# A change to a kernel

A Trainium2 kernel in Tile for eight cores. Each change is traced through the code before it is run; then its result is given, and at the end why.

## The inputs

From the reference program:

~~~python
D_MODEL = 2048
BATCH = 1
SEQ = 512
DEPTH = 1
CHUNK = 64
Q_BLOCK = 128
SSM_WIDTH = 1024
SSM_GROUP = 16
SSM_GROUPS = SSM_WIDTH // SSM_GROUP
SSM_STATE = 64
ATTN_WIDTH = 1024
N_HEADS = 8
HEAD_DIM = ATTN_WIDTH // N_HEADS // 2
V_DIM = 2 * HEAD_DIM
IN_WIDTH = SSM_WIDTH + 3 * ATTN_WIDTH + 2 * D_MODEL
_FF_RAW = -(-8 * D_MODEL // 3)
D_FF = -(-_FF_RAW // 256) * 256
N_BUCKETS = 32
MAX_DISTANCE = 128
RMS_EPS = 1e-6
SUBLN_EPS = 1e-5
kernel_name = "hybrid_s5_diffattn_gated_block"
~~~

The reference program's inputs, by name, type and shape, before any split over the cores:

~~~text
x: bfloat16 [1, 512, 2048]
norm1_w: bfloat16 [1, 2048]
w_in: bfloat16 [1, 2048, 8192]
lam_re: bfloat16 [1, 64, 64]
lam_im: bfloat16 [1, 64, 64]
log_step: bfloat16 [1, 64]
ssm_b_re: bfloat16 [1, 64, 64, 16]
ssm_b_im: bfloat16 [1, 64, 64, 16]
ssm_c_re: bfloat16 [1, 64, 16, 64]
ssm_c_im: bfloat16 [1, 64, 16, 64]
ssm_d: bfloat16 [1, 1024]
w_glu: bfloat16 [1, 1024, 1024]
b_glu: bfloat16 [1, 1024]
q_norm_w: bfloat16 [1, 64]
k_norm_w: bfloat16 [1, 64]
lambda_q1: bfloat16 [1, 64]
lambda_k1: bfloat16 [1, 64]
lambda_q2: bfloat16 [1, 64]
lambda_k2: bfloat16 [1, 64]
subln_w: bfloat16 [1, 128]
w_proj_ssm: bfloat16 [1, 1024, 2048]
w_proj_attn: bfloat16 [1, 1024, 2048]
w_out: bfloat16 [1, 2048, 2048]
rel_bias: bfloat16 [32, 8]
norm2_w: bfloat16 [1, 2048]
w_ffn_gate: bfloat16 [1, 2048, 5632]
w_ffn_up: bfloat16 [1, 2048, 5632]
w_ffn_down: bfloat16 [1, 5632, 2048]
~~~

## The kernel

This version passes the check below.

~~~python
import math
import ml_dtypes
import numpy as np
import concourse.bass as bass
from concourse import mybir
AF = mybir.ActivationFunctionType
ALU = mybir.AluOpType
AX = mybir.AxisListType
BF = mybir.dt.bfloat16
F32 = mybir.dt.float32
FH = mybir.dt.float16
GROUPS = [list(range(8))]
ALL = ("core_a", "core_b", "hbm")
MAGIC = float(1.5 * 2**23)
TWO_PI = 6.2831845
LAMBDA_INIT = 0.2
def input_shard_spec():
    return {
        "lam_re": (None, ALL, None),
        "lam_im": (None, ALL, None),
        "log_step": (None, ALL),
        "ssm_b_re": (None, ALL, None, None),
        "ssm_b_im": (None, ALL, None, None),
        "ssm_c_re": (None, ALL, None, None),
        "ssm_c_im": (None, ALL, None, None),
        "ssm_d": (None, ALL),
        "w_glu": (None, None, ALL),
        "b_glu": (None, ALL),
        "w_proj_ssm": (None, None, ALL),
        "w_proj_attn": (None, None, ALL),
        "w_out": (None, None, ALL),
        "rel_bias": (None, ALL),
        "w_ffn_gate": (None, None, ALL),
        "w_ffn_up": (None, None, ALL),
        "w_ffn_down": (None, None, ALL),
    }
def _bucket(rel):
    nb = 16
    ret = nb if rel > 0 else 0
    n = abs(rel)
    if n < 8:
        return ret + n
    return ret + min(15, 8 + int(math.floor(math.log(n / 8) / math.log(16) * 8 + 1e-9)))
def _consts():
    c = np.zeros((128, 520), np.float32)
    c[:, 0:128] = np.eye(128)
    c[:, 128:256] = 4.0 * np.arange(128)[None, :]
    c[:, 256:384] = np.kron(np.eye(4), np.ones((32, 32)))
    c[:, 384:389] = np.arange(5)[None, :]
    c[:, 392:520] = np.eye(128)[::-1]
    oh = np.zeros((32, 640), np.float32)
    for r in range(639):
        oh[_bucket(r - 511), r] = 1.0
    return c.astype(ml_dtypes.bfloat16), oh.astype(ml_dtypes.bfloat16)
def kernel(tc, ins, outs):
    nc = tc.nc
    V, S, G, T, SP = nc.vector, nc.scalar, nc.gpsimd, nc.tensor, nc.sync
    cnp, ohnp = _consts()
    cst_d = nc.inline_tensor(cnp, name="cst_tab")
    oh_d = nc.inline_tensor(ohnp, name="oh_tab")
    bias_d = nc.dram_tensor("bias_row", [1, 640], BF)
    pid_sp = SP.partition_id()
    ET = mybir.EngineType
    with (
        tc.sbuf_pool(name="wts", bufs=1) as wp,
        tc.sbuf_pool(name="mid", bufs=1) as mp,
        tc.psum_pool(name="ps", bufs=1) as pp,
    ):
        def mm(name, shape=(128, 512), dt=F32):
            return pp.tile(list(shape), dt, name=name, tag="mm", bufs=3)
        def pair(name, shape=(128, 2, 512), dt=F32):
            return pp.tile(list(shape), dt, name=name, tag="pair", bufs=2)
        def tp(name, shape=(128, 1024), dt=BF):
            return pp.tile(list(shape), dt, name=name, tag="tp", bufs=1)
        def W(shape, name, dt=BF):
            return wp.tile(list(shape), dt, name=name)
        def M(shape, name, dt=BF):
            return mp.tile(list(shape), dt, name=name)
        mG = [M([128, 8, 2, 256], f"mG{h}") for h in range(2)]
        x_ownT = M([128, 2, 512], "x_ownT")
        Wf = [W([128, 4, 1408], f"Wf{q}") for q in range(4)]
        early_cm = tc.sbuf_pool(name="early", bufs=1)
        ep = early_cm.__enter__()
        def E(shape, name, dt=BF, **kw):
            return ep.tile(list(shape), dt, name=name, **kw)
        def E8(shape, name, dt=BF):
            return ep.tile(list(shape), dt, name=name, tag="b8k", bufs=3)
        def E4(shape, name, dt=BF):
            return ep.tile(list(shape), dt, name=name, tag="b4k", bufs=1)
        def E2(shape, name, dt=F32):
            return ep.tile(list(shape), dt, name=name, tag="b2k", bufs=10)
        def E1(shape, name, dt=F32):
            return ep.tile(list(shape), dt, name=name, tag="b1k", bufs=8)
        tgate = E([128, 4, 512], "tgate")
        start_cm = tc.manual_schedule(engines={ET.SP, ET.Pool, ET.DVE, ET.Activation, ET.PE})
        start_cm.__enter__()
        xs = [E8([128, 2, 2048], f"xs{n}") for n in range(2)]
        xs = [xs[n // 2][:, n % 2] for n in range(4)]
        xv = ins["x"][0].rearrange("(n p) d -> p n d", p=128)
        cst = W([128, 520], "cst")
        w1r = E([16, 128], "w1r")
        oh = E2([32, 640], "oh", BF)
        relb = E([32, 1], "relb")
        SP.dma_start(out=xs[0], in_=xv[:, 0])
        SP.dma_start(out=cst[:], in_=cst_d[:, :])
        for n in range(1, 4):
            SP.dma_start(out=xs[n], in_=xv[:, n])
        S.dma_start(out=w1r[:], in_=ins["norm1_w"][0].rearrange("(k p) -> k p", p=128))
        G.dma_start(out=relb[:], in_=ins["rel_bias"][:, :])
        G.dma_start(out=oh[:], in_=oh_d[:, :])
        identb = cst[:, 0:128]
        kvec = cst[:, 128:256]
        mask32 = cst[:, 256:384]
        jvec = cst[:, 384:389]
        flipb = cst[:, 392:520]
        lam2 = E([128, 2, 4], "lam2")
        lst = E([128, 4], "lst")
        bin_ = E([128, 2, 4, 16], "bin_")
        cin = E([128, 2, 2, 64], "cin")
        for gl in range(2):
            S.dma_start(out=lst[gl * 64:gl * 64 + 64], in_=ins["log_step"][0].rearrange("(st gl) -> gl st", gl=2)[gl].partition_broadcast(64))
        for i, nm in enumerate(("lam_re", "lam_im")):
            G.dma_start(out=lam2[:, i], in_=ins[nm][0].rearrange("(st gl) s -> (gl s) st", gl=2))
        def bc_load(i):
            G.dma_start(out=bin_[:, i], in_=ins[("ssm_b_re", "ssm_b_im")[i]][0].rearrange("(st gl) s c -> (gl s) st c", gl=2))
            G.dma_start(out=cin[:, i, 0], in_=ins[("ssm_c_re", "ssm_c_im")[i]][0].rearrange("g c s -> (g c) s"))
        bc_load(0)
        bc_load(1)
        dcol = E([128, 1], "dcol")
        bglu = W([128, 1], "bglu")
        lam4 = E([128, 4, 64], "lam4")
        qkw = E([128, 2], "qkw")
        sublw = E([128, 1], "sublw")
        w2 = W([128, 2], "w2")
        xo = E2([128, 4, 256], "xo", BF)
        win = ins["w_in"][0]
        Wu = E4([128, 16, 128], "Wu")
        Wqkv = E([128, 16, 384], "Wqkv")
        Wgt = [E([128, 16, 256], f"Wgt{g}") for g in range(2)]
        Wgl = W([128, 8, 128], "Wgl")
        Wpa = W([128, 8, 256], "Wpa")
        Wps = W([128, 8, 256], "Wps")
        Wo = W([128, 16, 256], "Wo")
        def wcols(c0, n):
            return win[:, bass.ds(pid_sp * n + c0, n)].rearrange("(k p) c -> p k c", p=128)
        def col(t, nm):
            SP.dma_start(out=t, in_=ins[nm][0].rearrange("(p o) -> p o", o=1))
        SP.dma_start(out=Wu[:], in_=wcols(0, 128))
        col(dcol[:], "ssm_d")
        SP.dma_start(out=Wqkv[:, :, 0:128], in_=wcols(1024, 128))
        for d in range(2):
            col(qkw[d * 64:d * 64 + 64, 0:1], "q_norm_w")
        SP.dma_start(out=Wqkv[:, :, 128:256], in_=wcols(2048, 128))
        for d in range(2):
            col(qkw[d * 64:d * 64 + 64, 1:2], "k_norm_w")
        SP.dma_start(out=Wqkv[:, :, 256:384], in_=wcols(3072, 128))
        SP.dma_start(out=Wgt[0][:], in_=wcols(4096, 256))
        for i, nm in enumerate(("lambda_q1", "lambda_k1", "lambda_q2", "lambda_k2")):
            SP.dma_start(out=lam4[:, i], in_=ins[nm][0].partition_broadcast(128))
        onesf = W([128, 128], "onesf", F32)
        nhalf = W([128, 20], "nhalf", F32)
        w1f = W([128, 16], "w1f", F32)
        V.memset(onesf[:], 1.0)
        V.memset(nhalf[:, 0:16], -0.5)
        V.memset(nhalf[:, 16:20], -1.0)
        xTh = [E([128, 16, 256], f"xT{h}", FH) for h in range(2)]
        rb = E([128, 512], "rb", F32)
        rstd1 = E([128, 4], "rstd1", F32)
        ss1 = E([128, 8], "ss1", F32)
        def squares(n, a=True, v=True):
            if n == 0:
                dst = E2([128, 1024], "junk", BF)[:], E2([128, 1024], "junkv", BF)[:]
            else:
                dst = xs[n][:, 0:1024], xs[n][:, 1024:2048]
            if a:
                S.activation(dst[0], xs[n][:, 0:1024], AF.Square, scale=1.0 / math.sqrt(2048.0), accum_out=ss1[:, n:n + 1])
            if v:
                V.tensor_tensor_reduce(dst[1], xs[n][:, 1024:2048], xs[n][:, 1024:2048], 1.0 / 2048, 0.0, ALU.mult, ALU.add,
                                       accum_out=ss1[:, 4 + n:5 + n])
        ms4 = E([128, 4], "ms4", F32)
        mse = E([128, 4], "mse", F32)
        dgs = {}
        def stats():
            V.scalar_tensor_tensor(ms4[:], ss1[:, 0:4], 1e-6, ss1[:, 4:8], ALU.add, ALU.add)
            G.tensor_tensor(rstd1[:], ms4[:], nhalf[:, 0:4], ALU.pow)
            V.tensor_scalar(mse[:], ms4[:], 1e-6, None, ALU.mult)
        def diag(n):
            dgs[n] = E1([128, 128], f"dgx{n}", F32)
            V.tensor_scalar(dgs[n][:], identb, rstd1[:, n:n + 1], None, ALU.mult)
        def evac(eng, h, k, n, src):
            if eng is S:
                for z in range(n):
                    S.activation(xTh[h][:, k + z], src[:, z], AF.Copy, scale=w1f[:, k + z:k + z + 1])
            else:
                V.tensor_tensor(xTh[h][:, k:k + n], src, w1f[:, k:k + n].unsqueeze(2).to_broadcast([128, n, 256]), ALU.mult)
        def xpose(h):
            pts = [(mm if kg < 3 else pair)(f"xr{h}{kg}", (128, 4, 256), BF) for kg in range(4)]
            for i in range(2):
                if h == 0 and i == 1:
                    bias_row()
                for k in range(16):
                    T.transpose(pts[k // 4][:, k % 4, i * 128:(i + 1) * 128], xs[2 * h + i][:, k * 128:(k + 1) * 128], identb)
            for kg in range(4):
                evac((S, V)[kg % 2], h, kg * 4, 4, pts[kg][:])
        brow = E2([1, 640], "brow", BF)
        def bias_row():
            pw1 = tp("pw1", (128, 16), BF)
            T.transpose(pw1[:], w1r[:], identb[0:16, 0:16])
            V.tensor_copy(w1f[:], pw1[:])
            prb = pair("prb")
            T.matmul(prb[0:1, 0, :], relb[:], oh[:, 0:512], start=True, stop=True)
            T.matmul(prb[0:1, 1, 0:128], relb[:], oh[:, 512:640], start=True, stop=True)
            S.activation(brow[:], prb[0:1].rearrange("p a b -> p (a b)")[:, 0:640], AF.Copy)
            S.activation(dt_, lst[:], AF.Exp)
        identh = W([128, 128], "identh", FH)
        ident2 = W([128, 128], "ident2")
        Hb = E([128, 512], "Hb")
        Bj = E2([128, 4, 2, 4, 2, 16], "Bj", BF)
        Cj = E2([128, 4, 2, 4, 2, 16], "Cj", BF)
        Ck = E([128, 2, 4, 2, 16], "Ck")
        rho = E2([128, 4, 128], "rho", F32)
        def u_half(h):
            for k in range(16):
                T.matmul(pu[:, h * 256:(h + 1) * 256], Wu[:, k], xTh[h][:, k], start=(k == 0), stop=(k == 15))
        f = {}
        def sm(name, cols=4):
            f[name] = E([128, cols], "s_" + name, F32)
            return f[name][:]
        dt_ = sm("dt")
        for t in (Bj, Ck, Cj):
            V.memset(t[:], 0.0)
        pwm = tp("pwm", (128, 512), F32)
        for _ in range(6):
            T.matmul(pwm[:], Bj[:, 0, 0].rearrange("p s g c -> p (s g c)"), Bj[:].rearrange("p j r s g c -> p (j r s g c)")[:, 0:512], start=True, stop=True)
        squares(0)
        G.memset(Hb[64:128, 448:512], -1e30)
        xpose(0)
        lr, li, xx, ph, rr = sm("lr"), sm("li"), sm("xx"), sm("ph"), sm("rr")
        G.tensor_scalar(lr, lam2[:, 0], -1e-4, None, ALU.min)
        G.tensor_copy(li, lam2[:, 1])
        G.tensor_tensor(xx, lr, dt_, ALU.mult)
        G.tensor_tensor(ph, li, dt_, ALU.mult)
        G.tensor_scalar(ph, ph, 1.0 / (2 * math.pi), None, ALU.mult)
        G.tensor_scalar(rr, ph, MAGIC, MAGIC, ALU.add, ALU.subtract)
        G.tensor_tensor(ph, ph, rr, ALU.subtract)
        jx = E([128, 4, 5], "jx", F32)
        ang = E([128, 2, 4, 5], "ang", F32)
        jv = jvec.unsqueeze(1).to_broadcast([128, 4, 5])
        G.tensor_tensor(jx[:], xx.unsqueeze(2).to_broadcast([128, 4, 5]), jv, ALU.mult)
        G.tensor_tensor(ang[:, 0], ph.unsqueeze(2).to_broadcast([128, 4, 5]), jv, ALU.mult)
        G.tensor_scalar(ang[:, 1], ang[:, 0], 0.25, None, ALU.add)
        angr = E([128, 2, 4, 5], "angr", F32)
        G.tensor_scalar(angr[:], ang[:], MAGIC, MAGIC, ALU.add, ALU.subtract)
        G.tensor_tensor(ang[:], ang[:], angr[:], ALU.subtract)
        nr, t0, t1, den, fr, fi = sm("nr"), sm("t0"), sm("t1"), sm("den"), sm("fr"), sm("fi")
        G.tensor_tensor(t0, lr, lr, ALU.mult)
        G.tensor_tensor(t1, li, li, ALU.mult)
        G.tensor_tensor(den, t0, t1, ALU.add)
        G.tensor_tensor(den, den, nhalf[:, 16:20], ALU.pow)
        mag = E([128, 4, 5], "mag", F32)
        pu = tp("pu", (128, 512), F32)
        G.dma_start(out=bias_d[:, :], in_=brow[:])
        SP.dma_start(out=Hb[0:64], in_=bass.AP(bias_d, 0, [[1, 64], [1, 512]]))
        SP.dma_start(out=Hb[64:128, 0:448], in_=bass.AP(bias_d, 64, [[1, 64], [1, 448]]))
        SP.dma_start(out=Wgt[1][:], in_=wcols(6144, 256))
        col(sublw[:], "subln_w")
        col(bglu[:], "b_glu")
        SP.dma_start(out=w2[:], in_=ins["norm2_w"][0][bass.ds(pid_sp * 256, 256)].rearrange("(m p) -> p m", p=128))
        SP.dma_start(out=xo[:], in_=ins["x"][0][:, bass.ds(pid_sp * 256, 256)].rearrange("(n p) c -> p n c", p=128))
        SP.dma_start(out=Wgl[:], in_=ins["w_glu"][0].rearrange("(k p) c -> p k c", p=128))
        SP.dma_start(out=Wpa[:], in_=ins["w_proj_attn"][0].rearrange("(k p) c -> p k c", p=128))
        SP.dma_start(out=Wps[:], in_=ins["w_proj_ssm"][0].rearrange("(k p) c -> p k c", p=128))
        SP.dma_start(out=Wo[:], in_=ins["w_out"][0].rearrange("(k p) c -> p k c", p=128))
        def after(d, mark):
            if mark is not None:
                tc.add_manual_dep(d.ins, mark.ins.name, mybir.DependencyInfo(mybir.DependencyClass.Sync, mybir.DependencyReason.DATA), reason="load behind the exchange")
        def wf_load(q, part, mark=None):
            src = [ins[nm][0].rearrange("(k p) c -> p k c", p=128)[:, q * 4:q * 4 + 4] for nm in ("w_ffn_gate", "w_ffn_up")]
            if part == 0:
                after(SP.dma_start(out=Wf[q][:, :, 0:704], in_=src[0]), mark)
            else:
                after(SP.dma_start(out=Wf[q][:, :, 704:768], in_=src[1][:, :, 640:704]), mark)
                after(SP.dma_start(out=Wf[q][:, :, 768:1408], in_=src[1][:, :, 0:640]), mark)
        wf_load(0, 0)
        wf_load(0, 1)
        wf_load(1, 0)
        squares(1, a=False)
        S.activation(mag[:], jx[:], AF.Exp)
        th = sm("th")
        S.activation(th, xx, AF.Tanh, scale=0.5)
        sc = E([128, 2, 4, 5], "sc", F32)
        S.activation(sc[:], ang[:], AF.Sin, scale=TWO_PI)
        sh = sm("sh")
        S.activation(sh, ph, AF.Sin, scale=TWO_PI / 2)
        tang2 = E8([128, 2, 2, 4, 128], "tang2", F32)
        tang, tangr = tang2[:, 0], tang2[:, 1]
        def angles(sts):
            for st in sts:
                V.tensor_scalar(tang[:, 0, st], kvec, ph[:, st:st + 1], None, ALU.mult)
                V.tensor_scalar(tang[:, 1, st], kvec, ph[:, st:st + 1], 0.25, ALU.mult, ALU.add)
        angles((0, 1))
        xpose(1)
        er = E([128, 4, 5], "er", F32)
        ei = E([128, 4, 5], "ei", F32)
        G.tensor_tensor(er[:], mag[:], sc[:, 1], ALU.mult)
        G.tensor_tensor(ei[:], mag[:], sc[:, 0], ALU.mult)
        G.tensor_scalar(t0, mag[:, :, 1], 1.0, None, ALU.add)
        G.tensor_tensor(t0, t0, th, ALU.mult)
        G.tensor_tensor(t0, t0, sc[:, 1, :, 1], ALU.mult)
        G.tensor_tensor(t1, sh, sh, ALU.mult)
        G.tensor_scalar(t1, t1, -2.0, None, ALU.mult)
        G.tensor_tensor(nr, t1, t0, ALU.add)
        ni = ei[:, :, 1]
        G.tensor_tensor(t0, nr, lr, ALU.mult)
        G.tensor_tensor(t1, ni, li, ALU.mult)
        G.tensor_tensor(t0, t0, t1, ALU.add)
        G.tensor_tensor(fr, t0, den, ALU.mult)
        t2, t3 = sm("t2"), sm("t3")
        G.tensor_tensor(t2, ni, lr, ALU.mult)
        G.tensor_tensor(t3, nr, li, ALU.mult)
        G.tensor_tensor(t2, t2, t3, ALU.subtract)
        G.tensor_tensor(fi, t2, den, ALU.mult)
        bbr = E([128, 4, 16], "bbr", F32)
        bbi = E([128, 4, 16], "bbi", F32)
        u0 = E([128, 4, 16], "u0", F32)
        u1 = E([128, 4, 16], "u1", F32)
        frb = fr.unsqueeze(2).to_broadcast([128, 4, 16])
        fib = fi.unsqueeze(2).to_broadcast([128, 4, 16])
        G.tensor_tensor(u0[:], bin_[:, 0], frb, ALU.mult)
        G.tensor_tensor(u1[:], bin_[:, 1], fib, ALU.mult)
        G.tensor_tensor(bbr[:], u0[:], u1[:], ALU.subtract)
        G.tensor_tensor(u0[:], bin_[:, 1], frb, ALU.mult)
        G.tensor_tensor(u1[:], bin_[:, 0], fib, ALU.mult)
        G.tensor_tensor(bbi[:], u0[:], u1[:], ALU.add)
        G.tensor_copy(identh[:], identb)
        u_half(0)
        squares(2, a=False)
        squares(3, a=False)
        for n in range(1, 4):
            squares(n, v=False)
        V.tensor_copy(cin[:, :, 1], cin[:, :, 0])
        angles((2, 3))
        V.tensor_scalar(tangr, tang, MAGIC, MAGIC, ALU.add, ALU.subtract)
        stats()
        V.tensor_tensor(tang, tang, tangr, ALU.subtract)
        rot = E2([128, 2, 4, 128], "rot", BF)
        S.activation(rot[:], tang, AF.Sin, scale=TWO_PI)
        sn, cs = rot[:, 0], rot[:, 1]
        uT = E([128, 4, 128], "uT")
        ctf = E([128, 2, 4, 16], "ctf", F32)
        qv = tangr.rearrange("p a s k -> p (a s k)").rearrange("p (z j s c) -> p z j s c", z=4, j=4, s=4)
        qq = {t: [qv[:, z0 + z] for z in range(2)] for t, z0 in (("b", 0), ("c", 2))}
        def cmul(eng, dst, ar, ai, j0, neg, tag, ri):
            q0, q1 = qq[tag]
            def bc(e):
                return e[:, :, j0:j0 + 4].rearrange("p s j -> p j s").unsqueeze(3).to_broadcast([128, 4, 4, 16])
            def ab(a):
                return a.unsqueeze(1).to_broadcast([128, 4, 4, 16])
            if ri == 0:
                eng.tensor_tensor(q0, ab(ar), bc(er), ALU.mult)
                eng.tensor_tensor(q1, ab(ai), bc(ei), ALU.mult)
            else:
                eng.tensor_tensor(q0, ab(ar), bc(ei), ALU.mult)
                if neg:
                    eng.tensor_scalar(q0, q0, -1.0, None, ALU.mult)
                eng.tensor_tensor(q1, ab(ai), bc(er), ALU.mult)
            for gl in range(2):
                hp = slice(gl * 64, gl * 64 + 64)
                eng.tensor_tensor(dst[hp, :, ri, :, gl], q0[hp], q1[hp], ALU.subtract if (neg or ri == 0) else ALU.add)
        qT = E([128, 512], "qT", FH)
        kT = E([128, 512], "kT", FH)
        vt = E([128, 4, 128], "vt")
        oT = E([128, 512], "oT")
        pqs, rqs, qks, pvs = {}, {}, {}, []
        def v_mm(n):
            if not pvs:
                pvs.append(mm("pvv", (128, 4, 128)))
            for k in range(16):
                T.matmul(pvs[0][:, n], xTh[n // 2][:, k, (n % 2) * 128:(n % 2) * 128 + 128], Wqkv[:, k, 256:384], start=(k == 0), stop=(k == 15))
        def qkv_mm(n, k0, k1, c0=0, c1=256):
            if n not in pqs:
                pqs[n] = mm(f"pq{n}", (128, 256))
            for k in range(k0, k1):
                T.matmul(pqs[n][:, c0:c1], xTh[n // 2][:, k, (n % 2) * 128:(n % 2) * 128 + 128], Wqkv[:, k, c0:c1], start=(k == 0), stop=(k == 15))
        s4s, ptq = {}, {}
        def qkv_sq(n):
            s4s[n] = E([128, 4], f"s4{n}", F32)
            sq = E1([128, 4, 64], f"sq{n}", F32)
            for g in range(4):
                S.activation(sq[:, g], pqs[n][:, g * 64:(g + 1) * 64], AF.Square, accum_out=s4s[n][:, g:g + 1])
        def qkv_rs(n):
            s4 = s4s[n]
            G.tensor_scalar(s4[:], s4[:], 1.0 / 64, mse[:, n:n + 1], ALU.mult, ALU.add)
            rqs[n] = E([128, 4], f"rq{n}", F32)
            G.tensor_tensor(rqs[n][:], s4[:], nhalf[:, 0:4], ALU.pow)
        def v_out():
            for n in range(4):
                S.activation(vt[:, n], pvs[0][:, n], AF.Copy, scale=rstd1[:, n:n + 1])
        def qkv_norm(n):
            qk = E1([128, 4, 64], f"qk{n}", FH)
            V.tensor_tensor(qk[:], pqs[n][:, 0:256].rearrange("p (g d) -> p g d", g=4), rqs[n][:].unsqueeze(2).to_broadcast([128, 4, 64]), ALU.mult)
            qks[n] = qk
        def qkv_tr(n):
            ptq[n] = tp(f"pqk{n}", (128, 2, 128), FH)
            for i in range(2):
                T.transpose(ptq[n][:, i], qks[n][:, 2 * i:2 * i + 2].rearrange("p g d -> p (g d)"), identh[:])
        def qkv_out(n):
            S.activation(qT[:, n * 128:(n + 1) * 128], ptq[n][:, 0], AF.Copy)
            S.activation(kT[:, n * 128:(n + 1) * 128], ptq[n][:, 1], AF.Copy, scale=kscale)
        Ps, l2s, rls, Pds, ons = {}, {}, {}, {}, {}
        scs, mxs = {}, {}
        def at_scores(n):
            N = 128 * (n + 1)
            ps = pair(f"ps{n}")
            for m in range(2):
                hp = slice(64 * m, 64 * m + 64)
                T.matmul(ps[:, m, 0:N], flipb, Hb[:, 512 - N:512], start=True, stop=False)
                T.matmul(ps[:, m, 0:N], qT[hp, n * 128:(n + 1) * 128], kT[hp, 0:N], start=False, stop=True)
            scs[n] = ps
        def at_max(n):
            N = 128 * (n + 1)
            ps = scs[n]
            mx = E([128, 2], f"mx{n}", F32)
            V.tensor_reduce(mx[:], ps[:, :, 0:N], AX.X, ALU.max, negate=True)
            mxs[n] = mx
        def at_exp(n):
            N = 128 * (n + 1)
            ps, mx = scs[n], mxs[n]
            P = E2([128, 2, 512], f"P{n}", BF)
            l2 = E([128, 2], f"l2{n}", F32)
            for m in range(2):
                S.activation(P[:, m, 0:N], ps[:, m, 0:N], AF.Exp, bias=mx[:, m:m + 1], accum_out=l2[:, m:m + 1])
            Ps[n], l2s[n] = P, l2
        def at_diff(n):
            N = 128 * (n + 1)
            rl = E([128, 2], f"rl{n}", F32)
            V.reciprocal(rl[:], l2s[n][:])
            cc = E([128, 1], f"cc{n}", F32)
            V.scalar_tensor_tensor(cc[:], l2s[n][:, 0:1], nlam, rl[:, 1:2], ALU.mult, ALU.mult)
            Pd = E1([128, 512], f"Pd{n}", BF)
            V.scalar_tensor_tensor(Pd[:, 0:N], Ps[n][:, 1, 0:N], cc[:], Ps[n][:, 0, 0:N], ALU.mult, ALU.add)
            rls[n], Pds[n] = rl, Pd
        PTs, pos, ppt, sos, pt2s = {}, {}, {}, {}, {}
        def at_tr(n):
            ppt[n] = tp(f"ppt{n}", (128, 4, 128), BF)
            for b in range(n + 1):
                T.transpose(ppt[n][:, b], Pds[n][:, b * 128:(b + 1) * 128], identb)
        def at_pt(n):
            PTs[n] = E1([128, 4, 128], f"PT{n}", BF)
            return S.activation(PTs[n][:, 0:n + 1], ppt[n][:, 0:n + 1], AF.Copy)
        def at_pv(n):
            pos[n] = mm(f"po{n}", (128, 128))
            for b in range(n + 1):
                T.matmul(pos[n][:], PTs[n][:, b], vt[:, b], start=(b == 0), stop=(b == n))
        def at_sq(n):
            oj = E1([128, 128], f"oj{n}", F32)
            sos[n] = E([128, 1], f"so{n}", F32)
            return S.activation(oj[:], pos[n][:], AF.Square, scale=rls[n][:, 0:1], accum_out=sos[n][:])
        def at_rs(n):
            so = sos[n]
            G.tensor_scalar(so[:], so[:], 1.0 / 128, 1e-5, ALU.mult, ALU.add)
            G.tensor_tensor(so[:], so[:], nhalf[:, 0:1], ALU.pow)
        def at_nrm(n):
            ons[n] = E1([128, 128], f"on{n}", BF)
            return V.tensor_scalar(ons[n][:], pos[n][:], rls[n][:, 0:1], sos[n][:], ALU.mult, ALU.mult)
        def at_out(n):
            pt2s[n] = tp(f"pot{n}", (128, 128), BF)
            T.transpose(pt2s[n][:], ons[n][:], identb)
        def at_oT(n):
            return V.tensor_scalar(oT[:, n * 128:(n + 1) * 128], pt2s[n][:], subw, None, ALU.mult)
        def at_send(h):
            ah = slice(h * 256, h * 256 + 256)
            if c1 is None:
                open_c1()
            gather(c1, 1 + h, attnG[:, :, ah], oT[:, ah])
        pgs = {}
        def gate(h, g, k0=0, k1=16):
            ts = slice(h * 256, h * 256 + 256)
            if k0 == 0:
                pgs[h, g] = mm(f"pg{h}{g}", (128, 256))
            pg = pgs[h, g]
            for k in range(k0, k1):
                T.matmul(pg[:], Wgt[g // 2][:, k, (g % 2) * 128:(g % 2) * 128 + 128], xTh[h][:, k], start=(k == 0), stop=(k == 15))
        def gate_rb(h, g):
            V.tensor_tensor(pgs[h, g][:], pgs[h, g][:], rb[:, h * 256:h * 256 + 256], ALU.mult)
        def gate_tanh(h, g):
            return S.activation(tgate[:, g, h * 256:h * 256 + 256], pgs[h, g][:], AF.Tanh, scale=0.5)
        pxs = {}
        def pxo(m):
            pxs[m] = mm(f"pxo{m}", (128, 4, 128), BF)
            for n in range(4):
                T.transpose(pxs[m][:, n], xo[:, n, m * 128:(m + 1) * 128], identb)
        def pxo_out(m):
            S.activation(x_ownT[:, m], pxs[m][:].rearrange("p n t -> p (n t)"), AF.Copy)
        def uview(ap):
            return ap.rearrange("p (k i) -> p i k", i=4)
        u_half(1)
        pc = pair("pc", (128, 2, 128), BF)
        for i in range(2):
            T.transpose(pc[:, i], cin[:, i].rearrange("p d s -> p (d s)"), identb)
        qkv_mm(0, 0, 16, 0, 128)
        qkv_mm(1, 0, 16, 0, 128)
        for n in range(4):
            diag(n)
        kscale = sm("kscale", 1)
        V.tensor_tensor(kscale, qkw[:, 0:1], qkw[:, 1:2], ALU.mult)
        V.tensor_scalar(kscale, kscale, 0.125, None, ALU.mult)
        for gl in range(2):
            hp = slice(gl * 64, gl * 64 + 64)
            pcv = pc[hp].rearrange("p i (st gl c) -> p i st gl c", gl=2, c=16)
            V.tensor_copy(ctf[hp], pcv[:, :, :, gl])
            V.tensor_copy(Ck[hp, 0, :, gl], ctf[hp, 0])
            V.tensor_scalar(Ck[hp, 1, :, gl], ctf[hp, 1], -1.0, None, ALU.mult)
        cmul(G, Bj, bbr[:], bbi[:], 0, False, "b", 0)
        cmul(G, Cj, ctf[:, 0], ctf[:, 1], 1, True, "b", 0)
        cmul(V, Bj, bbr[:], bbi[:], 0, False, "c", 1)
        qkv_mm(2, 0, 16, 0, 128)
        prx = pair("prx", (128, 512))
        for n in range(4):
            T.matmul(prx[:, n * 128:(n + 1) * 128], onesf[:], dgs[n][:], start=True, stop=True)
        S.activation(rb[:], prx[:], AF.Copy)
        V.tensor_tensor(uT[:], uview(pu[:]), uview(rb[:]), ALU.mult)
        qkv_mm(0, 0, 16, 128, 256)
        qkv_sq(0)
        qkv_rs(0)
        qkv_mm(1, 0, 16, 128, 256)
        qkv_sq(1)
        qkv_rs(1)
        qkv_mm(2, 0, 16, 128, 256)
        BT = pb = pk = pbus = mts = vv = ww = rr4 = SS = py = g0 = g1 = yG = attnG = ygG = c1 = coll1 = k0 = None
        yg = E([128, 512], "yg")
        tg = E([128, 512], "tg")
        y2 = E([128, 512], "y2")
        Km = E([128, 4, 128], "Km")
        lt = E([128, 64], "lt", F32)
        ld = sm("ld", 2)
        nlam = sm("nlam", 1)
        subw = sm("subw", 1)
        dcf = sm("dcf", 1)
        w2f = W([128, 2], "w2f", F32)
        hb = E([128, 1], "hb", F32)
        def open_c1():
            nonlocal yG, attnG, ygG, c1, coll1
            yG = E8([128, 8, 512], "yG")
            attnG = E8([128, 8, 512], "attnG")
            ygG = E8([128, 8, 512], "ygG")
            coll1 = tc.collective(replica_groups=GROUPS, sems=7,
                                  shared_outs=[yG[:], attnG[:], ygG[:], mG[0][:], mG[1][:]])
            c1 = coll1.__enter__()
        def s_pb():
            nonlocal pb
            pb = tp("pb", (128, 4, 2, 128), BF)
            for j in range(4):
                for r in range(2):
                    T.transpose(pb[:, j, r], Bj[:, j, r].rearrange("p s g c -> p (s g c)"), identb)
        def s_bt():
            nonlocal BT
            BT = E2([128, 4, 2, 128], "BT", BF)
            S.activation(BT[:], pb[:], AF.Copy)
        def s_pk():
            nonlocal pk
            pk = pair("pk", (128, 4, 128), F32)
            for j in range(4):
                for st in range(4):
                    for r in range(2):
                        T.matmul(pk[:, j, st * 32:(st + 1) * 32], Bj[:, j, r].rearrange("p s g c -> p (s g c)"),
                                 Ck[:, r, st].rearrange("p g c -> p (g c)"), start=(r == 0), stop=(r == 1))
        def s_km():
            k0 = E2([128, 128], "k0")
            V.tensor_tensor(k0[:], pk[:, 0], mask32, ALU.mult)
            V.tensor_tensor(Km[:, 1:4], pk[:, 1:4], mask32.unsqueeze(1).to_broadcast([128, 3, 128]), ALU.mult)
            V.tensor_copy(dcf, dcol[:])
            V.scalar_tensor_tensor(Km[:, 0], identb, dcf, k0[:], ALU.mult, ALU.add)
        def s_lt():
            V.tensor_tensor_reduce(lt[:], lam4[:, 0], lam4[:, 1], 1.0, 0.0, ALU.mult, ALU.add, accum_out=ld[:, 0:1])
            V.tensor_tensor_reduce(lt[:], lam4[:, 2], lam4[:, 3], 1.0, 0.0, ALU.mult, ALU.add, accum_out=ld[:, 1:2])
        def s_ld():
            S.activation(ld, ld, AF.Exp)
        def s_nl():
            V.tensor_tensor(nlam, ld[:, 1:2], ld[:, 0:1], ALU.subtract)
            V.tensor_scalar(nlam, nlam, LAMBDA_INIT, None, ALU.subtract)
        def s_rho():
            G.tensor_copy(rho[:], mag[:, :, 4:5].to_broadcast([128, 4, 128]))
            G.memset(rho[:, :, 0:1], 0.0)
        def s_pbu():
            nonlocal pbus
            pbus = [pair(f"pbu{pr}") for pr in range(2)]
            for pr in range(2):
                for s2 in range(2):
                    st = pr * 2 + s2
                    rows = slice(32 * st, 32 * st + 32)
                    for r in range(2):
                        for i in range(4):
                            T.matmul(pbus[pr][:, s2, r * 128:(r + 1) * 128], BT[rows, 3 - i, r], uT[rows, i], start=(i == 0), stop=(i == 3))
        def alloc_v():
            nonlocal vv, mts
            if vv is None:
                va = E8([128, 2, 2, 4, 128], "va", F32)
                vb = E8([128, 2, 4, 2, 128], "vb", F32)
                vv = va[:, 0]
                mts = (va[:, 1].rearrange("p a (b c) t -> p (a b) c t", b=2), vb[:, 0])
        def mults(pr):
            alloc_v()
            ss = slice(pr * 2, pr * 2 + 2)
            br, bi = pbus[pr][:, :, 0:128], pbus[pr][:, :, 128:256]
            m = [mts[pr][:, z] for z in range(4)]
            V.tensor_tensor(m[0], br, cs[:, ss], ALU.mult)
            V.tensor_tensor(m[1], bi, sn[:, ss], ALU.mult)
            V.tensor_tensor(m[2], bi, cs[:, ss], ALU.mult)
            V.tensor_tensor(m[3], br, sn[:, ss], ALU.mult)
            V.tensor_tensor(vv[:, 0, ss], m[0], m[1], ALU.add)
        def vsub(pr):
            ss = slice(pr * 2, pr * 2 + 2)
            m = [mts[pr][:, z] for z in range(4)]
            G.tensor_tensor(vv[:, 1, ss], m[2], m[3], ALU.subtract)
        def s_sc0():
            nonlocal ww
            ww = E2([128, 2, 4, 128], "ww", BF)
            V.tensor_tensor_scan(ww[:, 0].rearrange("p s k -> p (s k)"), rho[:].rearrange("p s k -> p (s k)"),
                                 vv[:, 0].rearrange("p s k -> p (s k)"), 0.0, ALU.mult, ALU.add)
        def s_sc1():
            V.tensor_tensor_scan(ww[:, 1].rearrange("p s k -> p (s k)"), rho[:].rearrange("p s k -> p (s k)"),
                                 vv[:, 1].rearrange("p s k -> p (s k)"), 0.0, ALU.mult, ALU.add)
        def s_SS():
            nonlocal SS, rr4
            SS = E2([128, 2, 4, 128], "SS", BF)
            rr4 = E8([128, 4, 4, 128], "rr4")
            r0, r1, r2, r3 = (rr4[:, z] for z in range(4))
            V.tensor_tensor(r0, ww[:, 0], cs, ALU.mult)
            V.tensor_tensor(r1, ww[:, 1], sn, ALU.mult)
            V.tensor_tensor(SS[:, 0], r0, r1, ALU.subtract)
            V.tensor_tensor(r2, ww[:, 0], sn, ALU.mult)
            V.tensor_tensor(r3, ww[:, 1], cs, ALU.mult)
            V.tensor_tensor(SS[:, 1], r2, r3, ALU.add)
        def s_pyk():
            nonlocal py
            py = mm("py", (128, 4, 128))
            for j in range(4):
                T.matmul(py[:, j:4].rearrange("p i k -> p (i k)"), Km[:, j], uT[:, 0:4 - j].rearrange("p i k -> p (i k)"),
                         start=(j == 0), stop=False, skip_group_check=True)
        def s_pyc():
            for st in range(4):
                for i in range(4):
                    for r in range(2):
                        T.matmul(py[st * 32:(st + 1) * 32, i, 1:128], Cj[:, i, r, st].rearrange("p g c -> p (g c)"),
                                 SS[:, r, st, 0:127], start=False, stop=(r == 1 and i == 3), skip_group_check=True)
        def s_nl2():
            V.tensor_scalar(subw, sublw[:], 1.0 - LAMBDA_INIT, None, ALU.mult)
            V.tensor_copy(w2f[:], w2[:])
            V.tensor_scalar(hb[:], bglu[:], 0.5, None, ALU.mult)
        def s_g0a():
            nonlocal g0
            g0 = E2([128, 4, 128], "g0", F32)
            S.activation(g0[:], py[:], AF.Square)
        def s_g0d():
            V.tensor_scalar(g0[:], g0[:], 0.044715, 1.0, ALU.mult, ALU.add)
        def s_g1d():
            nonlocal g1
            g1 = E2([128, 4, 128], "g1", F32)
            V.tensor_tensor(g1[:], g0[:], py[:], ALU.mult)
        def s_g1a():
            S.activation(g1[:], g1[:], AF.Tanh, scale=math.sqrt(2.0 / math.pi))
        def s_y2():
            return V.scalar_tensor_tensor(y2[:].rearrange("p (k i) -> p i k", i=4), g1[:], 1.0, py[:], ALU.add, ALU.mult)
        def s_idn():
            G.tensor_scalar(ident2[:], identb, 2.0, None, ALU.mult)
        def gather(c, i, dst, src, pat="R p f -> S p R f", acq=None, sizes=None):
            inc = c.remote_dma_broadcast_einops(dst, src, remote_sem=c.sems[i], repeat=pat, sizes=sizes)
            c.wait_inc(c.sems[i], inc, acquire=[acq if acq is not None else dst])
        def s_gy():
            if c1 is None:
                open_c1()
            gather(c1, 0, yG[:], y2[:])
        pgl, pas, pzs, ams, mos = {}, {}, {}, {}, {}
        def glu_mm(h):
            ts = slice(h * 256, h * 256 + 256)
            pgl[h] = mm(f"pgl{h}", (128, 256))
            for k in range(8):
                T.matmul(pgl[h][:], Wgl[:, k], yG[:, k, ts], start=(k == 0), stop=(k == 7))
        def glu_act(h):
            S.activation(tg[:, h * 256:h * 256 + 256], pgl[h][:], AF.Tanh, scale=0.25, bias=hb[:])
        def glu_mul(h):
            ts = slice(h * 256, h * 256 + 256)
            return V.scalar_tensor_tensor(yg[:, ts], tg[:, ts], 1.0, y2[:, ts], ALU.add, ALU.mult)
        def glu_send(h):
            ts = slice(h * 256, h * 256 + 256)
            gather(c1, 3 + h, ygG[:, :, ts], yg[:, ts])
        def pa_mm(h, m):
            pas[h, m] = mm(f"pa{h}{m}", (128, 256))
            for k in range(8):
                T.matmul(pas[h, m][:], Wpa[:, k, m * 128:(m + 1) * 128], attnG[:, k, h * 256:h * 256 + 256], start=(k == 0), stop=(k == 7))
        def pa_mul(h, m):
            ams[h, m] = E1([128, 256], f"am{h}{m}", BF)
            return V.scalar_tensor_tensor(ams[h, m][:], tgate[:, 2 + m, h * 256:h * 256 + 256], 1.0, pas[h, m][:], ALU.add, ALU.mult)
        def pz_mm(h, m):
            pzs[h, m] = mm(f"pz{h}{m}", (128, 256))
            for k in range(8):
                T.matmul(pzs[h, m][:], Wps[:, k, m * 128:(m + 1) * 128], ygG[:, k, h * 256:h * 256 + 256], start=(k == 0), stop=(k == 7))
        def pz_mul(h, m):
            if h not in mos:
                mos[h] = E1([128, 2, 256], f"mo{h}", BF)
            bm = E1([128, 256], f"bm{h}{m}", F32)
            V.scalar_tensor_tensor(bm[:], tgate[:, m, h * 256:h * 256 + 256], 1.0, pzs[h, m][:], ALU.add, ALU.mult)
            V.scalar_tensor_tensor(mos[h][:, m], bm[:], 0.25, ams[h, m][:], ALU.mult, ALU.add)
        def mix_send(h):
            gather(c1, 5 + h, mG[h][:].rearrange("p r m f -> p r (m f)"), mos[h][:].rearrange("p m f -> p (m f)"))
        qkv_sq(2)
        s_lt()
        s_pb()
        s_pk()
        s_rho()
        s_bt()
        qkv_norm(1)
        s_km()
        qkv_mm(3, 0, 16)
        s_ld()
        cmul(G, Cj, ctf[:, 0], ctf[:, 1], 1, True, "b", 1)
        qkv_norm(0)
        s_nl()
        s_pbu()
        qkv_sq(3)
        v_mm(0)
        mults(0)
        v_mm(1)
        qkv_rs(3)
        mults(1)
        qkv_tr(0)
        v_mm(2)
        qkv_out(0)
        vsub(0)
        v_mm(3)
        qkv_rs(2)
        s_sc0()
        at_scores(0)
        v_out()
        vsub(1)
        qkv_norm(3)
        qkv_tr(1)
        at_max(0)
        gate(0, 3, 0, 8)
        s_idn()
        s_sc1()
        at_exp(0)
        gate(0, 1, 0, 8)
        qkv_out(1)
        s_SS()
        qkv_tr(3)
        gate(0, 1, 8, 16)
        qkv_out(3)
        at_scores(1)
        at_diff(0)
        gate(0, 3, 8, 16)
        gate_rb(0, 1)
        at_max(1)
        gate_tanh(0, 1)
        qkv_norm(2)
        s_pyk()
        at_exp(1)
        s_nl2()
        gate_rb(0, 3)
        s_pyc()
        mk_tg03 = gate_tanh(0, 3)
        at_diff(1)
        qkv_tr(2)
        gate(0, 0, 0, 8)
        qkv_out(2)
        s_g0a()
        at_tr(1)
        gate(0, 0, 8, 16)
        s_g0d()
        at_pt(1)
        s_g1d()
        at_pv(1)
        wf_load(2, 1, mk_tg03)
        at_tr(0)
        gate_rb(0, 0)
        at_scores(2)
        mk_oj1 = at_sq(1)
        s_g1a()
        at_rs(1)
        gate_tanh(0, 0)
        at_scores(3)
        s_y2()
        at_pt(0)
        at_nrm(1)
        s_gy()
        wf_load(3, 1, mk_oj1)
        at_max(2)
        at_out(1)
        at_pv(0)
        gate(0, 2, 0, 8)
        at_oT(1)
        at_sq(0)
        at_max(3)
        at_exp(2)
        at_rs(0)
        gate(1, 3, 0, 8)
        at_nrm(0)
        at_exp(3)
        at_diff(2)
        at_out(0)
        gate(1, 2, 0, 8)
        at_oT(0)
        at_send(0)
        at_diff(3)
        at_tr(2)
        gate(1, 2, 8, 16)
        mk_PT2 = at_pt(2)
        at_tr(3)
        gate_rb(1, 2)
        gate(0, 2, 8, 16)
        gate_tanh(1, 2)
        at_pt(3)
        at_pv(2)
        wf_load(2, 0, mk_PT2)
        gate_rb(0, 2)
        gate(1, 3, 8, 16)
        at_sq(2)
        mk_tg02 = gate_tanh(0, 2)
        at_rs(2)
        glu_mm(1)
        gate_rb(1, 3)
        at_nrm(2)
        gate_tanh(1, 3)
        at_pv(3)
        wf_load(3, 0, mk_tg02)
        glu_act(1)
        at_out(2)
        glu_mm(0)
        at_sq(3)
        at_oT(2)
        glu_mul(1)
        at_rs(3)
        pa_mm(0, 0)
        glu_act(0)
        glu_send(1)
        at_nrm(3)
        glu_mul(0)
        at_out(3)
        gate(1, 0, 0, 8)
        glu_send(0)
        at_oT(3)
        mk_am00 = pa_mul(0, 0)
        at_send(1)
        pa_mm(0, 1)
        pxo(0)
        pa_mul(0, 1)
        gate(1, 0, 8, 16)
        pxo_out(0)
        pz_mm(0, 1)
        wf_load(1, 1, mk_am00)
        gate_rb(1, 0)
        gate_tanh(1, 0)
        gate(1, 1, 0, 8)
        pz_mul(0, 1)
        pz_mm(0, 0)
        pxo(1)
        pz_mul(0, 0)
        gate(1, 1, 8, 16)
        pxo_out(1)
        mix_send(0)
        pa_mm(1, 1)
        gate_rb(1, 1)
        gate_tanh(1, 1)
        pa_mm(1, 0)
        pa_mul(1, 1)
        pz_mm(1, 1)
        pa_mul(1, 0)
        pz_mm(1, 0)
        pz_mul(1, 1)
        pz_mul(1, 0)
        mix_send(1)
        coll1.__exit__(None, None, None)
        early_cm.__exit__(None, None, None)
        late_cm = tc.sbuf_pool(name="late", bufs=1, reuse_waits="tile")
        lp = late_cm.__enter__()
        def L(shape, name, dt=BF, **kw):
            return lp.tile(list(shape), dt, name=name, **kw)
        x2T = L([128, 2, 512], "x2T")
        stG = [L([128, 8, 4], f"stG{h}") for h in range(2)]
        x2G = [L([128, 8, 512], f"x2G{h}") for h in range(2)]
        hG = L([128, 8, 5, 512], "hG")
        hH = L([128, 4, 512], "hH")
        outG = L([128, 4, 8, 256], "outG")
        Wd = L([128, 8, 5, 256], "Wd")
        WdH = L([128, 4, 256], "WdH")
        coll2 = tc.collective(replica_groups=GROUPS, sems=11,
                              shared_outs=[x2G[0][:], x2G[1][:], stG[0][:], stG[1][:], hG[:], hH[:], outG[:]])
        c2 = coll2.__enter__()
        rb2 = [L([128, 256], f"rb2{h}", F32) for h in range(2)]
        sqx = {}
        pays = [L([128, 512], f"pay{h}") for h in range(2)]
        def wout(h, m):
            ts = slice(h * 256, h * 256 + 256)
            pw = mm(f"pw{h}{m}", (128, 256))
            for k in range(16):
                T.matmul(pw[:], Wo[:, k, m * 128:(m + 1) * 128], mG[h][:, k // 2, k % 2], start=(k == 0), stop=(k == 15))
            xf = L([128, 256], f"xf{m}", F32)
            V.scalar_tensor_tensor(xf[:], pw[:], 0.5, x_ownT[:, m, ts], ALU.mult, ALU.add)
            V.tensor_scalar(pays[h][:, m * 256:(m + 1) * 256], xf[:], w2f[:, m:m + 1], None, ALU.mult)
            sqx[h, m] = L([128, 256], f"sqx{h}{m}", F32)
            S.activation(sqx[h, m][:], xf[:], AF.Square)
            V.tensor_copy(x2T[:, m, ts], xf[:])
        def stat_send(h):
            pst = pair(f"pst{h}", (128, 2), F32)
            for i in range(2):
                for m in range(2):
                    T.matmul(pst[:, i:i + 1], sqx[h, m][:, i * 128:(i + 1) * 128], onesf[:, 0:1], start=(m == 0), stop=(m == 1))
            st = L([128, 4], f"st{h}")
            V.tensor_copy(st[:, 0:2], pst[:])
            V.tensor_tensor(st[:, 2:4], pst[:], st[:, 0:2], ALU.subtract)
            gather(c2, 2 + h, stG[h][:], st[:])
        dgb = {}
        def stat_use(h):
            sr = L([128, 2], f"sr{h}", F32)
            V.tensor_reduce(sr[:], stG[h][:].rearrange("p r (z i) -> p i z r", z=2), AX.XY, ALU.add)
            V.tensor_scalar(sr[:], sr[:], 1.0 / 2048, 1e-6, ALU.mult, ALU.add)
            G.tensor_tensor(sr[:], sr[:], nhalf[:, 0:2], ALU.pow)
            for i in range(2):
                dgb[h, i] = L([128, 128], f"dgb{i}", F32)
                V.tensor_scalar(dgb[h, i][:], identb, sr[:, i:i + 1], None, ALU.mult)
        def stat_row(h):
            prr = pair(f"prr{h}", (128, 256), F32)
            for i in range(2):
                dg = dgb[h, i]
                T.matmul(prr[:, i * 128:(i + 1) * 128], onesf[:], dg[:], start=True, stop=True)
            S.activation(rb2[h][:], prr[:], AF.Copy)
        wout(0, 0)
        wout(0, 1)
        gather(c2, 0, x2G[0][:], pays[0][:])
        wout(1, 0)
        stat_send(0)
        wout(1, 1)
        gather(c2, 1, x2G[1][:], pays[1][:])
        dsrc = ins["w_ffn_down"][0].rearrange("(r f) c -> r f c", r=8)
        def wd_load(r, mark):
            after(SP.dma_start(out=Wd[:, r], in_=dsrc[r, 0:640].rearrange("(j p) c -> p j c", p=128)), mark)
            after(SP.dma_start(out=WdH[r * 16:(r + 1) * 16], in_=dsrc[r, 640:704].rearrange("(a b) c -> b a c", a=4)), mark)
        inc = [0, 0]
        for h in range(2):
            ts = slice(h * 256, h * 256 + 256)
            for j in range(6):
                pf = mm(f"pf{h}{j}", (128, 2, 256))
                rb = rb2[h]
                hid = L([128, 256], f"hid{h}{j}")
                gs = L([128, 256], f"gs{j % 2}", F32)
                us = L([128, 256], f"us{j % 2}", BF)
                tt = L([128, 256], f"tt{j % 2}", BF)
                hh = L([128, 256], f"hh{j % 2}", BF)
                if j < 5:
                    for z in range(2):
                        for k in range(16):
                            T.matmul(pf[:, z], Wf[k // 4][:, k % 4, z * 768 + j * 128:z * 768 + (j + 1) * 128],
                                     x2G[h][:, k // 2, (k % 2) * 256:(k % 2) * 256 + 256], start=(k == 0), stop=(k == 15))
                    pz, gp, up = slice(0, 128), pf[:, 0], pf[:, 1]
                    rg, ru = rb[:], rb[:]
                else:
                    for k in range(16):
                        T.matmul(pf[:, 0], Wf[k // 4][:, k % 4, 640:768],
                                 x2G[h][:, k // 2, (k % 2) * 256:(k % 2) * 256 + 256], start=(k == 0), stop=(k == 15))
                    pz, gp, up = slice(0, 64), pf[0:64, 0], pf[64:128, 0]
                    rg, ru = rb[0:64], rb[64:128]
                if h == 0 and j == 0:
                    stat_use(0)
                    stat_row(0)
                    stat_send(1)
                if h == 0 and j == 4:
                    stat_use(1)
                    stat_row(1)
                mark = V.tensor_tensor(gs[pz], gp, rg, ALU.mult)
                if h == 0 and 1 <= j <= 4:
                    wd_load(2 * j - 2, mark)
                    wd_load(2 * j - 1, mark)
                S.activation(tt[pz], gs[pz], AF.Tanh, scale=0.5)
                V.tensor_tensor(us[pz], up, ru, ALU.mult)
                V.scalar_tensor_tensor(hh[pz], tt[pz], 1.0, gs[pz], ALU.add, ALU.mult)
                V.tensor_tensor(hid[pz], hh[pz], us[pz], ALU.mult)
                if j < 5:
                    inc[h] += c2.remote_dma_broadcast_einops(hG[:, :, j, ts], hid[:], remote_sem=c2.sems[4 + h], repeat="R p f -> S p R f")
                else:
                    inc[h] += c2.remote_dma_broadcast_einops(hH[:, :, ts], hid[0:64], remote_sem=c2.sems[4 + h],
                                                             repeat="R (a b) f -> S (R b) a f", sizes={"a": 4, "b": 16})
            c2.wait_inc(c2.sems[4 + h], inc[h], acquire=[hG[:, :, :, ts], hH[:, :, ts]])
        si = 6
        for n in range(4):
            tn = slice(n * 128, n * 128 + 128)
            ob = L([128, 256], f"ob{n}")
            for c0, c1_ in ((0, 256),) if n < 3 else ((0, 128), (128, 256)):
                pd = mm(f"pd{n}{c0}", (128, 256))
                po = pd[:, 0:c1_ - c0]
                if c1_ - c0 == 256:
                    for m in range(2):
                        T.matmul(pd[:, m * 128:(m + 1) * 128], x2T[:, m, tn], ident2[:], start=(m == 0), stop=False, skip_group_check=True)
                else:
                    T.matmul(po, x2T[:, c0 // 128, tn], ident2[:], start=True, stop=False, skip_group_check=True)
                for j in range(5):
                    for r in range(8):
                        T.matmul(po, hG[:, r, j, tn], Wd[:, r, j, c0:c1_], start=False, stop=False, skip_group_check=True)
                for a in range(4):
                    T.matmul(po, hH[:, a, tn], WdH[:, a, c0:c1_], start=False, stop=(a == 3), skip_group_check=True)
                S.activation(ob[:, c0:c1_], po, AF.Copy, scale=0.5)
                gather(c2, si, outG[:, n, :, c0:c1_], ob[:, c0:c1_], acq=outG[:, n, :, c0:c1_])
                si += 1
                SP.dma_start(out=outs[0][0, n * 128:(n + 1) * 128, :].rearrange("p (r c) -> p r c", r=8)[:, :, c0:c1_], in_=outG[:, n, :, c0:c1_])
        coll2.__exit__(None, None, None)
        late_cm.__exit__(None, None, None)
        start_cm.__exit__(None, None, None)
~~~

## The check

Each version is built for the chip and then run in the instruction-level simulator with its race detector on. The run must end, and the outputs must be finite and agree with the reference within bounds. A version can fail by a data race, a semaphore race, a deadlock, NaN or inf, wrong values, a read of memory that it has not written, or a refusal by the build. The simulator fills memory that was never written with NaN and refuses most reads of bytes that still belong to an earlier tile. Tile gives a tile its slot at its first write; tiles of one tag take their slots in the order in which the code first writes them, while other ready work may be reordered; a deadlock over slots is found when the kernel is built. The race detector takes semaphore waits and drains, with what follows from them, as order. Queue order serves between TensorE's matmuls and transposes, except in the row-tile case below; on another engine it does not order a compute instruction's write after an earlier compute instruction's read, whatever the distance. It also counts as data races, when nothing orders them, two engines on one PSUM bank and 32-partition quadrant, reads included; two matmuls from different row tiles of one tiling mode into one bank and quadrant; and two Pool instructions in which different Q7 cores both read or both write the same 16 partitions, the cores being counted from each operand's start partition. A wait on an engine's compute instruction covers its earlier compute instructions. Most reads of SBUF or PSUM bytes last written under another tensor's name are refused, padding included.

## Change 1, to the kernel above

~~~diff
--- before.py
+++ after.py
@@ -9,6 +9,7 @@
 BF = mybir.dt.bfloat16
 F32 = mybir.dt.float32
 FH = mybir.dt.float16
+FR = mybir.dt.float32r
 GROUPS = [list(range(8))]
 ALL = ("core_a", "core_b", "hbm")
 MAGIC = float(1.5 * 2**23)
@@ -157,10 +158,10 @@
         SP.dma_start(out=Wgt[0][:], in_=wcols(4096, 256))
         for i, nm in enumerate(("lambda_q1", "lambda_k1", "lambda_q2", "lambda_k2")):
             SP.dma_start(out=lam4[:, i], in_=ins[nm][0].partition_broadcast(128))
-        onesf = W([128, 128], "onesf", F32)
+        onesf = W([128, 128], "onesf", FR)
         nhalf = W([128, 20], "nhalf", F32)
         w1f = W([128, 16], "w1f", F32)
-        V.memset(onesf[:], 1.0)
+        V.memset(onesf[:].bitcast(F32), 1.0)
         V.memset(nhalf[:, 0:16], -0.5)
         V.memset(nhalf[:, 16:20], -1.0)
         xTh = [E([128, 16, 256], f"xT{h}", FH) for h in range(2)]
@@ -185,7 +186,7 @@
             G.tensor_tensor(rstd1[:], ms4[:], nhalf[:, 0:4], ALU.pow)
             V.tensor_scalar(mse[:], ms4[:], 1e-6, None, ALU.mult)
         def diag(n):
-            dgs[n] = E1([128, 128], f"dgx{n}", F32)
+            dgs[n] = E1([128, 128], f"dgx{n}", FR)
             V.tensor_scalar(dgs[n][:], identb, rstd1[:, n:n + 1], None, ALU.mult)
         def evac(eng, h, k, n, src):
             if eng is S:
@@ -898,7 +899,7 @@
             xf = L([128, 256], f"xf{m}", F32)
             V.scalar_tensor_tensor(xf[:], pw[:], 0.5, x_ownT[:, m, ts], ALU.mult, ALU.add)
             V.tensor_scalar(pays[h][:, m * 256:(m + 1) * 256], xf[:], w2f[:, m:m + 1], None, ALU.mult)
-            sqx[h, m] = L([128, 256], f"sqx{h}{m}", F32)
+            sqx[h, m] = L([128, 256], f"sqx{h}{m}", FR)
             S.activation(sqx[h, m][:], xf[:], AF.Square)
             V.tensor_copy(x2T[:, m, ts], xf[:])
         def stat_send(h):
@@ -917,7 +918,7 @@
             V.tensor_scalar(sr[:], sr[:], 1.0 / 2048, 1e-6, ALU.mult, ALU.add)
             G.tensor_tensor(sr[:], sr[:], nhalf[:, 0:2], ALU.pow)
             for i in range(2):
-                dgb[h, i] = L([128, 128], f"dgb{i}", F32)
+                dgb[h, i] = L([128, 128], f"dgb{i}", FR)
                 V.tensor_scalar(dgb[h, i][:], identb, sr[:, i:i + 1], None, ALU.mult)
         def stat_row(h):
             prr = pair(f"prr{h}", (128, 256), F32)
~~~

### Trace

1. The hunks in order.
 - A name `FR = mybir.dt.float32r` is added.
 - `onesf` in pool `wts` becomes FR, still [128,128] and 512 B per partition; its memset goes through `.bitcast(F32)`.
 - `dgx{n}` (tag `b1k`, 8 slots) becomes FR.
 - `sqx{h}{m}` (pool `late`, [128,256]) becomes FR.
 - `dgb{i}` (pool `late`, [128,128]) becomes FR.
 - No semaphore, tag, bank, shape or index is edited.

2. Does space change? FR is a 4-byte type: `dgx` remains 128 × 4 = 512 B in a 1 KiB slot, `sqx` 1024 B, `dgb` 512 B. No size moves, so the allocator sees the same totals.

3. Do matmul operand types still agree? There are three consumers of `onesf`.
 - `T.matmul(prx[:, n*128:(n+1)*128], onesf[:], dgs[n][:])`: FR with FR.
 - `T.matmul(pst[:, i:i+1], sqx[h, m][...], onesf[:, 0:1])`: FR with FR.
 - `T.matmul(prr[:, i*128:(i+1)*128], onesf[:], dg[:])`: FR with FR.
 
 `nhalf`, a neighbour in the same lines, stays F32 and feeds only Pool `pow`. No mixed pair is left.

4. Are the bytes written under the right name before they are read? `V.memset(onesf[:].bitcast(F32), 1.0)` covers the same tile, 128 columns of 4 bytes, so Tile tracks the write on the same tensor. `diag(n)` runs for n = 0..3 before `prx`. Each `sqx[h, m]` is written whole by `S.activation(..., AF.Square)` in `wout` before `stat_send(h)`. `dgb` is written in `stat_use(h)` before `stat_row(h)`. NaN and stale-read questions end here.

5. Does order change? `dgb{i}` and `xf{m}` are named again for the second half as before; waits come from Tile's tracking of tiles. Issue order is unedited, and `pst`, `prr` and `prx` keep the `pair` tag with two slots of two banks. No new concurrent PSUM access appears.

6. Do the values hold? 1.0 and 0.0 are exact in any reduced float. `dgx` has one nonzero per column, so each `rb` element is rstd at the product's precision. `sqx` sums are divided by 2048 and go through a power of -0.5, which halves relative error. `stat_send` then splits the sum into two bf16 parts. A reduced mantissa in float32r would be far smaller than the bf16 rounding already in `pays` and `hid`. The Trainium skill does not say float32r's precision, but wrong values look unlikely.

7. Is each new operand a form the build takes? First trip, `prx`: stationary 128 columns, moving 128 columns, output 128 fp32 words: an ordinary shape. `prr` for i = 0, 1 is the same. `pst`, h = 0, i = 0, m = 0: stationary `sqx` [128,128], moving `onesf[:, 0:1]`, a single column, output one fp32 word at column 0; the last trip, i = 1, m = 1, writes one word at column 1, byte 4 of the bank. So the float32r multiply is asked for a one-column moving stream and for an output that starts on an odd word. Plain fp32 permitted it. The Trainium skill's PSUM page says float32r matmuls force the full column group in the instruction, a sign that this type is encoded apart from fp32; it does not state a width rule. With M = 128 the forced group equals the written one, so accumulation flags are unaffected.

8. Is the memset's view a legal producer? The skill's DMA page treats a float32r destination as a cast even from a float32r source, so writing FR is a conversion, not just a label. `dgs`, `sqx` and `dgb` are written with FR outputs and therefore converted. `onesf` alone is written as F32 bits and read as FR. The value 1.0 is unaffected, but a builder check that wants FR operands from FR-producing instructions would object to the type of this write. Whether such a check exists is not visible here.

9. Weighing. Space, order, initialisation and values close. What stays open is operand legality: the one-column float32r matmul in `stat_send`, at an odd output word, and `onesf` written through an F32 view. Either would be met at build, before any simulation. The forecast is a build refusal, most likely at the `pst` matmul, with a pass as the alternative if float32r carries no such restriction.

Verdict before the run: the build refuses it (chance of passing: 35 in 100).

### Result

The version passed the check.

## Why change 1 passed

A near version was refused by the build:

~~~text
AssertionError: memset: ap has dtype dt.float32r, which MEMSET cannot write (the compiler back end fails NEFF generation with NCC_IXCG864, an ISA check); memset a float32 bitcast of the access pattern instead, ap.bitcast(dt.float32), which fills it with the constant's float32 bits (a float32r matmul truncates the low 12 mantissa bits of whatever the tile holds)
~~~

From that version to this one:

~~~diff
--- before.py
+++ after.py
@@ -162,5 +162,5 @@
         nhalf = W([128, 20], "nhalf", F32)
         w1f = W([128, 16], "w1f", F32)
-        V.memset(onesf[:], 1.0)
+        V.memset(onesf[:].bitcast(F32), 1.0)
         V.memset(nhalf[:, 0:16], -0.5)
         V.memset(nhalf[:, 16:20], -1.0)
~~~

The change turns the four operands of the `prx`, `pst` and `prr` matmuls into float32r together, so no matmul mixes types. `dgx`, `sqx` and `dgb` are written by `V.tensor_scalar` and `S.activation`, and the build accepted those float32r outputs.

The place that could most easily break is `onesf`, the only float32r tile filled by a memset. `V.memset(onesf[:].bitcast(F32), 1.0)` keeps it right: the memset's operand is float32, the bytes belong to the same tile, and the later matmuls read them as float32r. The near version had `V.memset(onesf[:], 1.0)`, and the build refused it: `memset: ap has dtype dt.float32r, which MEMSET cannot write`. That rule comes from the message, which also prescribes the bitcast.

The message adds that a float32r matmul truncates the low 12 mantissa bits. 1.0 loses nothing. The `rstd1` values in `dgx`, the squares in `sqx` and the `sr` values in `dgb` lose at most about 2^-11 relative, less than the bf16 rounding of `pays` and `hid`. The check's bounds held. The one-column `pst` matmul was accepted too. Behaviour on a chip: not run.

The trace in hindsight. Step 8 came to the deciding line and read it backwards. It said a check "that wants FR operands from FR-producing instructions would object to the type of this write"; the real check objects to a memset whose access pattern is float32r, and the F32 view is what satisfies it. The diff itself pointed there: of the four tiles retyped, only the one written by a memset received a `.bitcast(F32)`. Step 8 also stretched a DMA rule about casts to the Vector and Scalar writes of `dgs`, `sqx` and `dgb`.

Step 7 turned the one-column `onesf[:, 0:1]` and the odd output word into a risk, though the page it cited does not state a width rule; the build took both. Step 9 then rested its refusal on this point and on step 8's F32 view. Step 6 reached a sound conclusion, though it left the precision unquantified, and steps 2 to 5 stand. Step 6 also misplaced the bf16 split: `stat_send` splits the raw sum before the exchange, and `stat_use` divides by 2048 and takes the power afterwards.

To carry over. When a tile is retyped to float32r, look at the instruction that writes each retyped tile: a memset must go through a float32 bitcast, while the Vector `tensor_scalar` and Scalar `activation` outputs here were accepted as float32r. Check too that both operands of each matmul were retyped together.
